# Transformer block: RWKV and gated-delta mixing, output projection, gated feed-forward

A Trainium2 kernel in raw Bass, and a series of changes to it. Each change is traced through the code, then its result is given.

The kernel processes 256 tokens of width 2048 in successive blocks, with each engine running its own instruction stream and semaphores ordering the streams. A first block normalises and transposes the input, builds masks on Pool and computes the low-rank projections. A loop over 16 units of 128 columns then mixes tokens, while weights for the next unit are loaded, split into high and low parts by ACT and DVE, and projected by PE into PSUM banks 4 to 7. Named steps count instructions per unit on one semaphore per engine, and counters such as `quantum_done`, `lo_ready` and `pass_out` guard the shared buffers. The last blocks apply the output projection and the gated feed-forward with the same split-and-multiply stream.

## The inputs

The reference program's inputs, by name, type and shape:

~~~text
x: float32 [1, 256, 2048]
norm_mix_pre: float32 [1, 2048]
norm_mix_post: float32 [1, 2048]
norm_ffn_pre: float32 [1, 2048]
norm_ffn_post: float32 [1, 2048]
w_in: float32 [1, 2048, 18912]
rwkv_mix: float32 [1, 6592]
rwkv_w0: float32 [1, 2048]
rwkv_w2: float32 [1, 96, 2048]
rwkv_a0: float32 [1, 2048]
rwkv_a2: float32 [1, 96, 2048]
rwkv_g2: float32 [1, 256, 2048]
rwkv_k_k: float32 [1, 2048]
rwkv_k_a: float32 [1, 2048]
rwkv_r_k: float32 [1, 32, 64]
rwkv_ln_w: float32 [1, 2048]
rwkv_ln_b: float32 [1, 2048]
gdn_conv_w: float32 [1, 4, 6144]
gdn_a_log: float32 [1, 16]
gdn_dt_bias: float32 [1, 16]
gdn_norm_w: float32 [1, 128]
w_out: float32 [1, 2048, 2048]
ffn_w_gate: float32 [1, 2048, 5632]
ffn_w_up: float32 [1, 2048, 5632]
ffn_w_down: float32 [1, 5632, 2048]
~~~

## The kernel

This version passes the check below. Parts that the changes do not touch are left out, as marked.

~~~python
from contextlib import ExitStack
import math
import numpy as np
import concourse.bass as bass
from concourse import mybir
F32 = mybir.dt.float32
F32R = mybir.dt.float32r
I32 = mybir.dt.int32
ALU = mybir.AluOpType
ACT = mybir.ActivationFunctionType
AX = mybir.AxisListType
P = 128
D = 2048
T = 256
NT = T // P
KC = D // P
NU = D // P
CH = 64
RH = 64
FF = 5632
FB = FF // 512
FKC = FF // P
LORA_W, LORA_A, LORA_G = 96, 96, 256
COL_LORA = 3 * D
COL_QKV = 3 * D + LORA_W + LORA_A + LORA_G
COL_Z = COL_QKV + 3 * D
COL_BETA = COL_Z + D
COL_GATE = COL_BETA + 32
NORM_EPS = 1e-6
GN_EPS = 64e-5
KAPPA = math.exp(-0.5)
PW = 384
QU = 24
QL = 16
(MIX_R, MIX_K, MIX_V, W0, A0, K_K, K_A, R_K) = range(8)
TAP = (8, 11, 16, 19)
NORM1, NORM2 = 14, 15
OMM, OKA, HW0, HA0 = 22, 25, 26, 27
NPAR = 28
# ... lines 40 to 47 left out
    def after(self, name, unit=0):
        return unit * self.n + self.names.index(name) + 1
    def step(self, name, ins):
        ins.then_inc(self.sem, self.at(name))
# ... lines 52 to 55 left out
    def step(ins):
        name = next(names)
        done.step(name, ins)
        dve.wait_ge(done.sem, done.after(name, unit))
# ... lines 60 to 65 left out
def build(nc, a, out):
    with ExitStack() as ctx:
        def sb(name, shape, dt=F32, c=ctx):
            return c.enter_context(nc.sbuf_tensor(name, shape, dt))
        def sem(name):
            return ctx.enter_context(nc.semaphore(name))
        ps = ctx.enter_context(nc.psum_tensor("ps", [P, 8, 512], F32))
# ... lines 73 to 88 left out
        mix_ctx = ctx.enter_context(ExitStack())
        def mb(name, shape, dt=F32):
            return sb(name, shape, dt, mix_ctx)
        raw = [mb(f"raw{i}", [P, 8, PW]) for i in range(3)]
        hi = [mb(f"hi{i}", [P, 2, PW], F32R) for i in range(2)]
        lo = [mb(f"lo{i}", [P, 2, PW], F32R) for i in range(2)]
        tlw = mb("tlw", [LORA_W, T])
        tla = mb("tla", [LORA_A, T])
        tlg = mb("tlg", [P, 2, T])
        bg = mb("bg", [P, NT, 2, NU])
        cum_up = mb("cum_up", [P, P])
        strict_up = mb("strict_up", [P, P])
        strict_lo = mb("strict_lo", [P, P])
        m4 = mb("m4", [P, 4, P])
        lev = mb("lev", [P, 7, P])
        ones = mb("ones", [P, 1])
        headsel = mb("headsel", [P, 2])
        eps4 = mb("eps4", [P, 4])
        st_scale = mb("st_scale", [P, 6])
        st_eps = mb("st_eps", [P, 6])
        restart = mb("restart", [P, T])
        gnw = mb("gnw", [P, P])
        def columns(j, u):
            if j == 0:
                return [u * P, D + u * P, 2 * D + u * P]
            if j == 1:
# ... lines 115 to 134 left out
        def split_lo(dve, u, q, w=PW):
# ... lines 136 to 138 left out
            nc.vector.tensor_tensor(lo[q % 2][:, :, 0:w], raw[fill % 3][:, 2 * (q % 4):2 * (q % 4) + 2, 0:w],
                                    hi[q % 2][:, :, 0:w].bitcast(F32), ALU.subtract).then_inc(lo_ready, 1)
        def project(pe, u, q, w=PW):
            base = 0 if u is None else QL + QU * u
            j = q // 8
            if q % 8 == 0:
                if u is not None:
                    pe.wait_ge(pass_out, 3 * u + 2 + (0 if j == 0 else j - 1))
            pe.wait_ge(lo_ready, base + q + 1)
            for k in range(2):
# ... lines 149 to 156 left out
            last.then_inc(quantum_done, 1)
        def pass_columns(u, j):
            return 2 + 3 * u + j + 1
        G8 = range(KC // 2)
# ... lines 161 to 196 left out
        lnb = mb("lnb", [P, P])
        def load_lora(eng, u):
            eng.dma_start(w2s[:], a["rwkv_w2"][0][:, bass.ds(u * P, P)]).then_inc(lora_in, 16)
            eng.dma_start(a2s[:], a["rwkv_a2"][0][:, bass.ds(u * P, P)]).then_inc(lora_in, 16)
        def load_gate(eng, u):
            g2 = a["rwkv_g2"][0].rearrange("(k p) n -> p k n", p=P)
            eng.dma_start(g2s[:], g2[:, :, bass.ds(u * P, P)]).then_inc(gate_in, 16)
        def load_ln(eng, u):
            for dst, src in ((lnw, "rwkv_ln_w"), (lnb, "rwkv_ln_b")):
                eng.dma_start(dst[:], a[src][0][bass.ds(u * P, P)].partition_broadcast(P)).then_inc(ln_in, 16)
        N_SMALL = 21
        with ExitStack() as c1:
# ... lines 209 to 225 left out
            with nc.Block() as block:
                @block.sync
                def _(sp):
                    sp.dma_start(xt[:], a["x"][0].rearrange("(t p) n -> p t n", p=P)).then_inc(x_in, 16)
                    def rows(v):
                        return v.rearrange("(u p) -> u p", p=P)
                    mix = a["rwkv_mix"][0]
                    vecs = [mix[0:D], mix[D:2 * D], mix[2 * D:3 * D], a["rwkv_w0"][0], a["rwkv_a0"][0],
                            a["rwkv_k_k"][0], a["rwkv_k_a"][0], a["rwkv_r_k"][0].rearrange("h n -> (h n)")]
                    for i, v in enumerate(vecs):
                        sp.dma_start(prow[0][16 * i:16 * i + 16, :], rows(v)).then_inc(small_in, 16)
                    conv = a["gdn_conv_w"][0]
                    for i in range(2):
                        sp.dma_start(prow[1][48 * i:48 * i + 48, :], rows(conv[i])).then_inc(small_in, 16)
                        sp.dma_start(prow[2][48 * i:48 * i + 48, :], rows(conv[2 + i])).then_inc(small_in, 16)
                    sp.dma_start(prow[1][96:112, :], rows(a["norm_mix_pre"][0])).then_inc(small_in, 16)
                    sp.dma_start(prow[1][112:128, :], rows(a["norm_ffn_pre"][0])).then_inc(small_in, 16)
                    with nc.allow_non_contiguous_dma(reason="a few hundred single values"):
                        for i, (c0, n) in enumerate(lora_cols):
                            sp.dma_start(lmix[0:n, i:i + 1],
                                         mix[3 * D + c0:3 * D + c0 + n].rearrange("(p a) -> p a", a=1)
                                         ).then_inc(small_in, 16)
                    sp.dma_start(alog[:], a["gdn_a_log"][0].partition_broadcast(P)).then_inc(small_in, 16)
                    sp.dma_start(dtb[:], a["gdn_dt_bias"][0].partition_broadcast(P)).then_inc(small_in, 16)
                    sp.dma_start(gnw[:], a["gdn_norm_w"][0].partition_broadcast(P)).then_inc(small_in, 16)
                    for fill in range(4):
                        j, half = fill // 2, fill % 2
                        if fill >= 3:
                            sp.wait_ge(lo_ready, 4 * fill - 8)
                        segs = ([(0, COL_LORA, P), (P, COL_LORA + P, P), (2 * P, COL_LORA + 2 * P, P)] if j == 0
                                else [(0, COL_LORA + PW, 64), (64, COL_BETA, 16), (80, COL_BETA + 16, 16)])
                        for at, col, n in segs:
                            sp.dma_start(raw[fill % 3][:, :, at:at + n],
                                         w_in3[:, 8 * half:8 * half + 8, col:col + n]
                                         ).then_inc(weights_in[fill % 3], 16)
                @block.gpsimd
                def _(pool):
                    load_lora(pool, 0)
                    load_gate(pool, 0)
                    load_ln(pool, 0)
                    made = [0]
                    def chain(ins):
                        made[0] += 1
                        ins.then_inc(masks_made, 1)
                        pool.wait_ge(masks_made, made[0])
                    def keep(tile, pattern, base, cm, op=ALU.is_ge, fill=0.0):
                        chain(nc.gpsimd.affine_select(out=tile, in_=tile, compare_op=op, fill=fill, base=base,
                                                      pattern=pattern, channel_multiplier=cm))
                    def chunks(tile):
                        return tile.rearrange("p (b j) -> p b j", j=CH)
                    chain(nc.gpsimd.memset(ident[:], 0.0))
                    keep(ident[:], [[-1, P]], 0, 1, ALU.not_equal, 1.0)
                    for tile, base in ((cum_up, 0), (strict_up, -1)):
                        chain(nc.gpsimd.memset(tile[:], 1.0))
                        keep(chunks(tile[:]), [[CH, 2], [1, CH]], base, -1)
                        keep(chunks(tile[:]), [[-CH, 2], [0, CH]], 0, 1)
                    chain(nc.gpsimd.memset(strict_lo[:], 1.0))
                    keep(chunks(strict_lo[:]), [[-CH, 2], [-1, CH]], -1, 1)
                    keep(chunks(strict_lo[:]), [[CH, 2], [0, CH]], CH - 1, -1)
                    for i in range(6):
                        m = 1 << i
                        nb = P // (2 * m)
                        v = lev[:, i, :].rearrange("p (b e j) -> p b e j", e=2, j=m)
                        chain(nc.gpsimd.memset(lev[:, i, :], 0.0))
                        chain(nc.gpsimd.memset(v[:, :, 0, :], 1.0))
                        keep(v[:, :, 0, :], [[-2 * m, nb], [0, m]], -m, 1)
                        keep(v[:, :, 0, :], [[2 * m, nb], [0, m]], 2 * m - 1, -1)
                    v = lev[:, 6, :].rearrange("p (b e) -> p b e", e=2)
                    chain(nc.gpsimd.memset(lev[:, 6, :], 0.0))
                    keep(v[:, :, 1], [[-2, P // 2]], 0, 1, ALU.not_equal, 1.0)
                    chain(nc.gpsimd.memset(ones[:], 1.0))
                    chain(nc.gpsimd.memset(headsel[:], 1.0))
                    keep(headsel[:, 0:1], [[0, 1]], RH - 1, -1)
                    keep(headsel[:, 1:2], [[0, 1]], -RH, 1)
                    chain(nc.gpsimd.memset(restart[:], 1.0))
                    chain(nc.gpsimd.memset(restart[:].rearrange("p (c j) -> p c j", j=CH)[:, :, 0:1], 0.0))
                    nc.gpsimd.memset(eps4[:, 0:2], 1e-6)
                    nc.gpsimd.memset(eps4[:, 2:4], 4e-6)
                    nc.gpsimd.memset(st_scale[:, 0:4], 1.0 / RH)
                    nc.gpsimd.memset(st_scale[:, 4:6], 1.0 / P)
                    nc.gpsimd.memset(st_eps[:, 0:4], GN_EPS)
                    nc.gpsimd.memset(st_eps[:, 4:6], NORM_EPS)
                    for i, msk in enumerate((strict_up, cum_up, strict_up, cum_up)):
                        nc.gpsimd.tensor_copy(m4[:, i, :], msk[:])
                @block.scalar
                def _(act):
                    A, D_, Pe = pre_act, pre_dve, pre_pe
                    act.wait_ge(x_in, 16)
                    for t in range(NT):
                        if t:
                            act.wait_ge(A.sem, A.after("ss0"))
                        A.step(f"ss{t}", nc.scalar.activation(junk[:], xt[:, t, :], ACT.Square,
                                                              accum_out=ss[:, t:t + 1]))
                    act.wait_ge(D_.sem, D_.after("rs10"))
                    for t in range(NT):
                        A.step(f"xs{t}", nc.scalar.activation(xt[:, t, :], xt[:, t, :], ACT.Copy,
                                                              scale=rx[:, t:t + 1]))
                    act.wait_ge(D_.sem, D_.after("par"))
                    transpose_x_act(act, A, Pe, NORM1)
                    for q in range(QL):
                        split_hi(act, None, q, PW if q < 8 else 96)
                    for j, w in ((0, PW), (1, 96)):
                        act.wait_ge(quantum_done, 8 * (j + 1))
                        for t in range(NT):
                            last = nc.scalar.activation(lp[:, t, PW * j:PW * j + w], ps[:, 4 + 2 * j + t, 0:w],
                                                        ACT.Copy)
                        last.then_inc(pass_out, 1)
                    act.wait_ge(Pe.sem, Pe.after("lora"))
                    act.wait_ge(D_.sem, D_.after("lomm3"))
# ... lines 335 to 341 left out
                    A.step("tlg", nc.scalar.activation(tlg[:], lf[:, 2:4, :], ACT.Tanh, scale=0.5))
                    act.wait_ge(pass_out, 2)
                    A.step("beta", nc.scalar.activation(bg[:, :, 0, :], lp[:, :, 448:464], ACT.Tanh, scale=0.5))
                    A.step("alog", nc.scalar.activation(alog[:], alog[:], ACT.Exp))
# ... lines 346 to 350 left out
                def _(dve):
                    A, D_, Pe = pre_act, pre_dve, pre_pe
                    def step(name, ins):
                        D_.step(name, ins)
                        dve.wait_ge(D_.sem, D_.after(name))
                    dve.wait_ge(A.sem, A.after("ss1"))
                    step("var", nc.vector.tensor_scalar(ss[:], ss[:], 1.0 / D, NORM_EPS, ALU.mult, ALU.add))
                    rsqrt(nc, dve, D_, "rs", 0, rx[:], ss[:], rt[:])
                    dve.wait_ge(Pe.sem, Pe.after("par"))
                    step("par", nc.vector.tensor_copy(par2[:, 0:352], ps[:, 0, 0:352]))
                    transpose_x_dve(dve, D_, A, NORM1)
                    for name, src, dst, num, f0, f1 in (("omm", MIX_R, OMM, 3, -1.0, 1.0), ("oka", K_A, OKA, 1, -1.0, 1.0),
                                                        ("hw0", W0, HW0, 1, 0.5, 0.0), ("ha0", A0, HA0, 1, 0.5, 0.0)):
                        step(name, nc.vector.tensor_scalar(par[:, dst:dst + num, :], par[:, src:src + num, :], f0, f1,
                                                           ALU.mult, ALU.add))
                    dve.wait_ge(small_in, 16 * N_SMALL)
                    for i, (_, n) in enumerate(lora_cols):
                        step(f"lomm{i}", nc.vector.tensor_scalar(lomm[0:n, i:i + 1], lmix[0:n, i:i + 1], -1.0, 1.0,
# ... lines 369 to 391 left out
                def _(pe):
                    A, D_, Pe = pre_act, pre_dve, pre_pe
                    pe.wait_ge(masks_made, 2)
                    pe.wait_ge(small_in, 16 * N_SMALL)
                    for i, nr in enumerate((P, P, 96)):
                        last = nc.tensor.transpose(ps[:, 0, P * i:P * i + nr], prow[i][0:nr, :], ident[0:nr, 0:nr])
                    Pe.step("par", last)
                    pe.wait_ge(D_.sem, D_.after("par"))
                    pe.wait_ge(A.sem, A.after("xs1"))
                    transpose_x_pe(pe, Pe, xt, D_)
                    pe.wait_ge(D_.sem, D_.after("lo7"))
                    for q in range(QL):
                        project(pe, None, q, PW if q < 8 else 96)
                    pe.wait_ge(pass_out, 2)
                    for i, (c0, n) in enumerate(lora_cols):
                        for t in range(NT):
                            last = nc.tensor.transpose(
                                ps[0:n, i // 2, (i % 2) * T + t * P:(i % 2) * T + (t + 1) * P],
                                lp[:, t, c0:c0 + n], ident[:])
                    Pe.step("lora", last)
        with ExitStack() as c2:
# ... lines 413 to 475 left out
            LV = range(5)
            CN = range(T // CH)
# ... lines 478 to 497 left out
            A, V, E, G = (Steps(act_sem, act_names), Steps(dve_sem, dve_names), Steps(pe_sem, pe_names),
                          Steps(pool_sem, pool_names))
            def cols(t):
                return slice(t * P, (t + 1) * P)
            def half(tile, m, odd):
                return tile.rearrange("p a (b e j) -> p a b e j", e=2, j=m)[:, :, :, odd, :]
            def half1(tile, m, odd):
                return tile.rearrange("p (b e j) -> p b e j", e=2, j=m)[:, :, odd, :]
            def mix_pe(pe, u, more):
                q_at = [0]
                def fill(n):
                    if more:
                        for _ in range(n):
                            project(pe, u + 1, q_at[0])
                            q_at[0] += 1
                def after(steps, name):
                    pe.wait_ge(steps.sem, steps.after(name, u))
                def mm(o, l, r, start=True, stop=True):
                    return nc.tensor.matmul(o, l, r, start=start, stop=stop, skip_group_check=True)
                pe.wait_ge(A.sem, u * A.n)
                pe.wait_ge(pass_out, pass_columns(u, 0))
                for i in range(3):
                    for t in range(NT):
                        last = nc.tensor.transpose(ps[:, i // 2, (i % 2) * T + t * P:(i % 2) * T + (t + 1) * P],
                                                   pu[:, t, i * P:(i + 1) * P], ident[:])
                E.step("tr1", last)
                pe.wait_ge(pass_out, pass_columns(u, 1))
                for i in range(3):
                    for t in range(NT):
                        last = nc.tensor.transpose(ps[:, 2 + i // 2, (i % 2) * T + t * P:(i % 2) * T + (t + 1) * P],
                                                   pu[:, t, PW + i * P:PW + (i + 1) * P], ident[:])
                E.step("tr2", last)
                fill(3)
                pe.wait_ge(lora_in, 32 * u + 32)
                after(V, "sk")
                mm(ps[:, 0, 0:T], w2s[:], tlw[:])
# ... lines 534 to 646 left out
                E.step("mT", last)
            def take_out(act, u, j, mixing):
                act.wait_ge(quantum_done, QL + QU * u + 8 * (j + 1))
                if mixing is not None:
                    who, name = ((E, "tr1"), (E, "tr2"), (V, "gb"))[j]
                    act.wait_ge(who.sem, who.after(name, mixing))
                for t in range(NT):
                    last = nc.scalar.activation(pu[:, t, j * PW:(j + 1) * PW], ps[:, 4 + 2 * (j % 2) + t, 0:PW],
                                                ACT.Copy)
                last.then_inc(pass_out, 1)
            def mix_act(act, u, more):
                q_at = [0]
# ... lines 659 to 665 left out
                def after(steps, name):
                    act.wait_ge(steps.sem, steps.after(name, u))
                def fn(name, o, i, f=ACT.Copy, **kw):
                    A.step(name, nc.scalar.activation(o, i, f, **kw))
                act.wait_ge(pass_out, pass_columns(u, 2))
                fn("gates", thg, pu[:, :, 2 * PW:3 * PW], ACT.Tanh, scale=0.5)
                fill(3)
# ... lines 673 to 685 left out
                after(V, "kx")
                fn("sqk", sq[:, 0, :], kk[:], ACT.Square)
                fn("tq", th[:].rearrange("p (a b) -> p a b", a=3), qkv[:], ACT.Tanh, scale=0.5)
                after(V, "cex")
                fn("wex", wex[:], wex[:], ACT.Exp, scale=-KAPPA)
                fn("winv", winv[:], cum[:], ACT.Exp, scale=KAPPA)
                fn("winc", winc[:], cum[:], ACT.Exp, scale=-KAPPA)
                after(V, "silu")
                fn("sqq", sq[:, 1:3, :], qkv[:, 0:2, :], ACT.Square)
                fill(4)
                after(E, "rows")
                fn("egr", egr[:], ps[:, 3, 0:T], ACT.Exp)
                fn("ege", ege[:].rearrange("p a b -> p (a b)"), ps[:, 3, T:T + 4], ACT.Exp)
                after(V, "dl1")
                fn("edt", dd[:, :, 0, :], dd[:, :, 0, :], ACT.Exp)
                fn("edl", dd[:, :, 1, :], dd[:, :, 1, :], ACT.Exp, scale=-1.0)
                after(V, "rr")
                for h in range(2):
                    hp = slice(RH * h, RH * h + RH)
                    fn(f"ah{h}", arh[hp, h, :, :], ar[hp, :, :])
                fill(1)
# ... lines 707 to 717 left out
                for c in CN:
# ... lines 719 to 724 left out
                    after(E, f"c2_{c}")
                    fn(f"un{c}", un[b][rb, :], ps[rb, 2, 0:P], scale=-1.0)
                    after(E, f"c4_{c}")
                    fn(f"y{c}", yy[rb, t, :], ps[rb, 2, P:2 * P])
                    fn(f"o{c}", oo[rb, t, :], ps[rb, 3, P:2 * P])
                fill(3)
                after(V, "yc")
                fn("ysq", sq[:, 0, :], yy[:].rearrange("p a b -> p (a b)"), ACT.Square)
                after(A, "o3")
                fn("osq", sq[:, 1, :], oo[:].rearrange("p a b -> p (a b)"), ACT.Square)
                if more:
                    take_out(act, u + 1, 2, u)
                after(E, "mT")
                fn("mT", mixT[:, bass.ds(u, 1), :], ps[:, 1:2, 0:T])
            def mix_dve(dve, u, more):
                q_at = [0]
                def fill(n):
                    if more:
                        for _ in range(n):
                            split_lo(dve, u + 1, q_at[0])
                            q_at[0] += 1
                def after(steps, name):
                    dve.wait_ge(steps.sem, steps.after(name, u))
                def done(name):
                    after(V, name)
                def tt(name, o, x, y, op=ALU.mult):
                    V.step(name, nc.vector.tensor_tensor(o, x, y, op))
# ... lines 752 to 919 left out
                after(E, "gate")
                done("ybv")
                tt("yg", yy[:], yy[:], ps[:, 0, 0:T].rearrange("p (a b) -> p a b", a=NT))
                done("yg")
                tt("yga", yy[:], yy[:], ga[:])
                after(G, "ogb")
                done("yga")
                tt("mix", yy[:], yy[:], oo[:], ALU.add)
            def mix_pool(pool, u, more):
                def after(steps, name):
                    pool.wait_ge(steps.sem, steps.after(name, u))
                    pool.wait_ge(masks_made, 2)
                def tt(name, o, x, y, op=ALU.mult):
                    G.step(name, nc.gpsimd.tensor_tensor(o, x, y, op))
                after(E, "tr1")
                G.step("za", nc.gpsimd.memset(yb[0][:], 0.0))
                G.step("zb", nc.gpsimd.memset(yb[1][:], 0.0))
                G.step("up", nc.gpsimd.tensor_copy(up[:].unsqueeze(2), par[:, :, bass.ds(u, 1)]))
                for t in range(NT):
                    last = nc.gpsimd.tensor_copy(ub[:, t, :].unsqueeze(2), bg[:, t, :, bass.ds(u, 1)])
                G.step("ub", last)
                after(G, "ub")
                G.step("uh", nc.gpsimd.tensor_scalar(uh[:].unsqueeze(2), ub[:, :, 0:1], 0.5, None, ALU.mult))
                if more:
                    after(E, "norms")
                    load_lora(pool, u + 1)
                after(A, "edl")
                for t in range(NT):
                    tt(f"dm{t}", dm[:, t, 0:2, :], dd[:, t, 0:1, :].to_broadcast([P, 2, P]), m4[:, 0:2, :])
                tt("dml", dm[:, :, 2, :], dd[:, :, 1, :], strict_lo[:].unsqueeze(1).to_broadcast([P, NT, P]))
                after(A, "v")
                for b in range(2):
                    rb = slice(CH * b, CH * b + CH)
                    after(G, ("dml", "vp0")[b])
                    G.step(f"vp{b}", nc.gpsimd.tensor_copy(vp[b][rb, :, :], vt[rb, :, :]))
                after(G, "vp1")
                after(V, "bon")
                tt("bv", bv[:].rearrange("p t (h j) -> p t h j", h=2), vt[:].rearrange("p t (h j) -> p t h j", h=2),
                   bon[:].unsqueeze(3).to_broadcast([P, NT, 2, RH]))
                pool.wait_ge(ln_in, 32 * u + 32)
                after(G, "bv")
                tt("bvb", bv[:], bv[:], lnb[:].unsqueeze(1).to_broadcast([P, NT, P]), ALU.add)
                after(V, "l1")
                lt1 = lev[:, 6:7, :]
                tt("xtm", xt_[:, 0:4, :], tr[:, :, 0, :], lt1.to_broadcast([P, 4, P]))
                tt("xtg", xt_[:, 4:6, :], tg[:, :, 0, :], lt1.to_broadcast([P, 2, P]))
                after(G, "xtg")
                tt("xti", xt_[:], ident[:].unsqueeze(1).to_broadcast([P, 6, P]), xt_[:], ALU.subtract)
                for i in range(3):
                    after(E, f"X{i}")
                    G.step(f"z{i}", nc.gpsimd.memset(yb[i % 2][:], 0.0))
                if more:
                    after(E, "gate")
                    load_gate(pool, u + 1)
                after(V, "r10")
                tt("on", oo[:], oo[:], rs[:, 4:6].unsqueeze(2).to_broadcast([P, NT, P]))
                after(G, "on")
                tt("onw", oo[:], oo[:], gnw[:].unsqueeze(1).to_broadcast([P, NT, P]))
                after(G, "onw")
                tt("ogb", oo[:], oo[:], gb[:])
                if more:
                    after(V, "ybv")
                    load_ln(pool, u + 1)
            with nc.Block() as block:
                @block.sync
                def _(sp):
                    load_unit_weights(sp, 0)
                    with sp.Fori(1, NU) as u:
                        load_unit_weights(sp, u)
                @block.gpsimd
                def _(pool):
                    for tile in (arh, vp[0], vp[1], un[0], un[1], vn[0], vn[1], st):
                        nc.gpsimd.memset(tile[:], 0.0)
                    with pool.Fori(0, NU - 1) as u:
                        mix_pool(pool, u, True)
                    mix_pool(pool, NU - 1, False)
                @block.scalar
                def _(act):
                    for q in range(QU):
                        split_hi(act, 0, q)
                        if q in (9, 17):
                            take_out(act, 0, q // 8 - 1, None)
                    take_out(act, 0, 2, None)
                    with act.Fori(0, NU - 1) as u:
                        mix_act(act, u, True)
                    mix_act(act, NU - 1, False)
                @block.vector
                def _(dve):
                    for q in range(QU):
                        split_lo(dve, 0, q)
                    with dve.Fori(0, NU - 1) as u:
                        mix_dve(dve, u, True)
                    mix_dve(dve, NU - 1, False)
                @block.tensor
                def _(pe):
                    for q in range(QU):
                        project(pe, 0, q)
                    with pe.Fori(0, NU - 1) as u:
                        mix_pe(pe, u, True)
                    mix_pe(pe, NU - 1, False)
        mix_ctx.close()
        CB = 512
        NB = D // CB
# ... lines 1023 to 1035 left out
        def stage_hi(act, s, n, src):
            if not (isinstance(n, int) and n < 2):
                act.wait_ge(s.used, n - 1)
            nc.scalar.activation(whi[s.par][:], src, ACT.Copy).then_inc(s.hi, 1)
            s.par ^= 1
        def stage_lo(dve, s, n, src):
            dve.wait_ge(s.hi, n + 1)
            nc.vector.tensor_tensor(wlo[s.par][:], src, whi[s.par][:].bitcast(F32), ALU.subtract).then_inc(s.lo, 1)
            s.par ^= 1
        def stage_mm(pe, s, n, left_hi, left_lo, o, first, last):
            pe.wait_ge(s.lo, n + 1)
            for k in range(2):
                for t in range(NT):
# ... lines 1049 to 1051 left out
                    nc.tensor.matmul(o(t), left_hi[:, k, xs], wlo[s.par][:, k, :], start=False, stop=False,
                                     skip_group_check=True)
                    mm = nc.tensor.matmul(o(t), left_lo[:, k, xs], whi[s.par][:, k, :], start=False,
                                          stop=last and k == 1, skip_group_check=True)
            mm.then_inc(s.used, 1)
            s.par ^= 1
        post_act = [f"sq{i}" for i in range(2 * NB)]
        post_dve = ["sum", "var"] + rsqrt_names("p") + ["n0", "n1", "a0", "a1"]
        def post_norm_act(act, A, junk, used, n):
            act.wait_ge(used, n)
            for t in range(NT):
                for b in range(NB):
                    if t + b:
                        act.wait_ge(A.sem, A.after(f"sq{t * NB + b - 1}"))
                    A.step(f"sq{t * NB + b}", nc.scalar.activation(junk, ps[:, 2 * b + t, :], ACT.Square,
                                                                   accum_out=ssy[:, t, b:b + 1]))
        def post_norm_dve(dve, A, V, y, base, dst):
            def done(name):
                dve.wait_ge(V.sem, V.after(name))
            dve.wait_ge(A.sem, A.after(f"sq{2 * NB - 1}"))
            V.step("sum", nc.vector.tensor_reduce(ssx[:], ssy[:], AX.X, ALU.add))
            done("sum")
            V.step("var", nc.vector.tensor_scalar(ssx[:], ssx[:], 1.0 / D, NORM_EPS, ALU.mult, ALU.add))
# ... lines 1075 to 1084 left out
        with ExitStack() as c3:
# ... lines 1086 to 1088 left out
            S = Stream("out")
            x1_in, row_in = sem("x1_in"), sem("row_in")
            A = Steps(sem("out_act"), ["xh"] + post_act + ["ss0", "ss1", "xs0", "xs1"] + [f"hi{g}" for g in G8])
            V = Steps(sem("out_dve"), ["xl"] + post_dve + ["v2"] + rsqrt_names("q") + [f"lo{g}" for g in G8])
            E = Steps(sem("out_pe"), [f"x{g}" for g in G8])
            w3 = a["w_out"][0].rearrange("(kc p) n -> p kc n", p=P)
            QB = KC // 2
            def quantum(q):
                return wr[:, (q // 2) % 4, 2 * (q % 2):2 * (q % 2) + 2, :]
            with nc.Block() as block:
                @block.sync
                def _(sp):
                    def load(b, i):
                        sp.dma_start(wr[:, i, :, :], w3[:, 4 * i:4 * i + 4, bass.ds(b * CB, CB)]
                                     ).then_inc(S.landed[i], 16)
                    for i in range(4):
                        load(0, i)
                    sp.dma_start(x1[:], a["x"][0].rearrange("(t p) n -> p t n", p=P)).then_inc(x1_in, 16)
                    sp.dma_start(row[:], a["norm_mix_post"][0].partition_broadcast(P)).then_inc(row_in, 16)
                    with sp.Fori(1, NB) as b:
                        for i in range(4):
                            sp.wait_ge(S.lo, b * QB + 2 * i + 2 - QB)
                            load(b, i)
                @block.scalar
                def _(act):
                    S.par = 0
                    A.step("xh", nc.scalar.activation(xh[:], keep[:], ACT.Copy))
                    def block_hi(b):
                        for q in range(QB):
                            if q % 2 == 0:
                                act.wait_ge(S.landed[q // 2], b * 16 + 16)
                            stage_hi(act, S, b * QB + q, quantum(q))
                    block_hi(0)
                    with act.Fori(1, NB) as b:
                        block_hi(b)
                    post_norm_act(act, A, junk[:, 0:CB], S.used, NB * QB)
                    for t in range(NT):
                        act.wait_ge(V.sem, V.after(f"a{t}"))
                        if t:
                            act.wait_ge(A.sem, A.after("ss0"))
                        A.step(f"ss{t}", nc.scalar.activation(junk[:], x2[:, t, :], ACT.Square,
                                                              accum_out=ssx[:, t:t + 1]))
                    act.wait_ge(V.sem, V.after("q10"))
                    for t in range(NT):
                        A.step(f"xs{t}", nc.scalar.activation(y1[:, t, :], x2[:, t, :], ACT.Copy,
                                                              scale=rr[:, t:t + 1]))
                    transpose_x_act(act, A, E, NORM2)
                @block.vector
                def _(dve):
                    S.par = 0
                    dve.wait_ge(A.sem, A.after("xh"))
                    V.step("xl", nc.vector.tensor_tensor(xl[:], keep[:], xh[:].bitcast(F32), ALU.subtract))
                    def block_lo(b):
                        for q in range(QB):
                            stage_lo(dve, S, b * QB + q, quantum(q))
                    with dve.Fori(0, NB) as b:
                        block_lo(b)
                    dve.wait_ge(x1_in, 16)
                    dve.wait_ge(row_in, 16)
                    post_norm_dve(dve, A, V, y1[:], x1[:], x2)
                    dve.wait_ge(A.sem, A.after("ss1"))
                    V.step("v2", nc.vector.tensor_scalar(ssx[:], ssx[:], 1.0 / D, NORM_EPS, ALU.mult, ALU.add))
                    dve.wait_ge(V.sem, V.after("v2"))
                    rsqrt(nc, dve, V, "q", 0, rr[:], ssx[:], rtm[:])
                    transpose_x_dve(dve, V, A, NORM2)
                @block.tensor
                def _(pe):
                    S.par = 0
                    pe.wait_ge(V.sem, V.after("xl"))
                    with pe.Fori(0, NB) as b:
                        for q in range(QB):
                            stage_mm(pe, S, b * QB + q, xh[:, 2 * q:2 * q + 2, :], xl[:, 2 * q:2 * q + 2, :],
                                     lambda t: ps[:, bass.ds(b * NT + t, 1), :], q == 0, q == QB - 1)
                    pe.wait_ge(A.sem, A.after("xs1"))
                    transpose_x_pe(pe, E, y1, V)
# ... lines 1164 to 1170 left out
        S = Stream("ffn")
# ... lines 1172 to 1176 left out
        A = Steps(sem("ffn_act"), post_act)
        V = Steps(sem("ffn_dve"), post_dve)
# ... lines 1179 to 1181 left out
        QF = 2 * (KC // 2)
        QD = QF * FB
        JD = FKC // 2
# ... lines 1185 to 1188 left out
        with nc.Block() as block:
            @block.sync
            def _(sp):
                def load(jb, f, first):
                    if not (first and f < 4):
                        sp.wait_ge(S.lo, jb * QF + 2 * f - 6)
                    w = wg if f < 4 else wu
                    kc = 4 * (f % 4)
                    sp.dma_start(wr[:, f % 4, :, :], w[:, kc:kc + 4, bass.ds(jb * CB, CB)]
                                 ).then_inc(S.landed[f % 4], 16)
                for f in range(8):
                    load(0, f, True)
                sp.dma_start(row[:], a["norm_ffn_post"][0].partition_broadcast(P)).then_inc(row2_in, 16)
                with sp.Fori(1, FB) as jb:
                    for f in range(8):
                        load(jb, f, False)
                def load_down(j, s, split):
                    sp.wait_ge(S.lo, split)
                    src = wd[j] if isinstance(j, int) else wd[bass.ds(j, 1)].rearrange("o p k n -> p (o k) n")
                    sp.dma_start(wr[:, 2 * s:2 * s + 2, :, :].rearrange("p k a c -> p k (a c)"), src
                                 ).then_inc(down_in[s], 16)
                load_down(0, 0, QD - 4)
                load_down(1, 1, QD)
                with sp.Fori(1, JD // 2) as jj:
                    for s in range(2):
                        load_down(jj * 2 + s, s, jj * (2 * NB) + (QD + (s + 1) * NB - 2 * NB))
                sp.wait_ge(V.sem, V.after("a1"))
                sp.dma_start(out[0].rearrange("(t p) n -> p t n", p=P), y2[:]).then_inc(result_out, 16)
                sp.wait_ge(result_out, 16)
            @block.scalar
            def _(act):
                S.par = 0
                def store(jb):
                    act.wait_ge(turned, jb + 1)
                    nc.scalar.activation(hidT[:, bass.ds(jb * 4, 4), :],
                                         ps[:, 4:6, :].rearrange("p a (k c) -> p (a k) c", c=T), ACT.Copy
                                         ).then_inc(stored, 1)
                def block_act(jb, first):
                    for q in range(QF):
                        if q % 2 == 0:
                            act.wait_ge(S.landed[(q // 2) % 4], jb * 32 + 16 * (q // 8 + 1))
                        stage_hi(act, S, jb * QF + q, quantum(q))
                        if q == 3 and not first:
                            store(jb - 1)
                        if q == 9:
                            act.wait_ge(S.used, jb * QF + QF // 2)
                            nc.scalar.activation(tg_[:], ps[:, 0:2, :], ACT.Tanh, scale=0.5).then_inc(tanh_done, 1)
                block_act(0, True)
                with act.Fori(1, FB) as jb:
                    block_act(jb, False)
                store(FB - 1)
                def down_act(j, s, n, landed):
                    if not isinstance(j, int):
                        act.wait_ge(S.used, n - NB)
                    nc.scalar.activation(hh[s][:], hidT[:, bass.ds(j * 2, 2), :], ACT.Copy).then_inc(left_hi, 1)
                    act.wait_ge(down_in[s], landed)
                    for b in range(NB):
                        stage_hi(act, S, n + b, down_quantum(s, b))
                act.wait_ge(stored, FB)
                for s in range(2):
                    down_act(s, s, QD + NB * s, 16)
                with act.Fori(1, JD // 2) as jj:
                    for s in range(2):
                        down_act(jj * 2 + s, s, jj * (2 * NB) + (QD + NB * s), jj * 16 + 16)
                post_norm_act(act, A, tg_[:, 0, :], S.used, QD + NB * JD)
            @block.vector
            def _(dve):
                S.par = 0
                def hidden(jb):
                    dve.wait_ge(S.used, jb * QF + QF)
                    if not (isinstance(jb, int) and jb == 0):
                        dve.wait_ge(turned, jb)
                    nc.vector.scalar_tensor_tensor(hid[:], gg[:], 0.5, ps[:, 2:4, :], ALU.mult, ALU.mult
                                                   ).then_inc(hidden_done, 1)
                def block_dve(jb, first):
                    for q in range(QF):
                        stage_lo(dve, S, jb * QF + q, quantum(q))
                        if q == 1 and not first:
                            dve.wait_ge(gate_done, jb)
                            hidden(jb - 1)
                        if q == 9:
                            dve.wait_ge(tanh_done, jb + 1)
                            nc.vector.scalar_tensor_tensor(gg[:], tg_[:], 1.0, ps[:, 0:2, :], ALU.add, ALU.mult
                                                           ).then_inc(gate_done, 1)
                block_dve(0, True)
                with dve.Fori(1, FB) as jb:
                    block_dve(jb, False)
                dve.wait_ge(gate_done, FB)
                hidden(FB - 1)
                def down_dve(j, s, n):
                    dve.wait_ge(left_hi, j + 1)
                    nc.vector.tensor_tensor(hl[s][:], hidT[:, bass.ds(j * 2, 2), :], hh[s][:].bitcast(F32),
                                            ALU.subtract).then_inc(left_lo, 1)
                    for b in range(NB):
                        stage_lo(dve, S, n + b, down_quantum(s, b))
                for s in range(2):
                    down_dve(s, s, QD + NB * s)
                with dve.Fori(1, JD // 2) as jj:
                    for s in range(2):
                        down_dve(jj * 2 + s, s, jj * (2 * NB) + (QD + NB * s))
                dve.wait_ge(row2_in, 16)
                post_norm_dve(dve, A, V, y2[:], x2, y2[:])
# ... lines 1291 to 1327 left out
_INS = ["x", "norm_mix_pre", "norm_mix_post", "norm_ffn_pre", "norm_ffn_post", "w_in", "rwkv_mix", "rwkv_w0",
        "rwkv_w2", "rwkv_a0", "rwkv_a2", "rwkv_g2", "rwkv_k_k", "rwkv_k_a", "rwkv_r_k", "rwkv_ln_w", "rwkv_ln_b",
        "gdn_conv_w", "gdn_a_log", "gdn_dt_bias", "gdn_norm_w", "w_out", "ffn_w_gate", "ffn_w_up", "ffn_w_down"]
def kernel(**inputs):
# ... lines 1332 to 1335 left out
    for name in _INS:
        v = np.ascontiguousarray(inputs[name])
        arrays[f"in_{name}"] = v
        aps[name] = nc.dram_tensor(f"in_{name}", v.shape, mybir.dt.from_np(v.dtype), kind="ExternalInput").ap()
    out = nc.dram_tensor("out_x", (1, T, D), F32, kind="ExternalOutput").ap()
# ... lines 1341 to 1344 left out
~~~

## The check

Each version is built for the chip and then run in the instruction-level simulator with its race detector on. The run must end, and the outputs must be finite and agree with the reference within bounds. A version can fail by a data race (a PSUM bank conflict among them), a semaphore race, a deadlock, NaN or inf, wrong values, a read of memory that it has not written, or a refusal by the build. The simulator fills memory that was never written with NaN and refuses most reads of bytes that still belong to an earlier tile.

## Change 1, to the kernel above

~~~diff
--- before.py
+++ after.py
@@ -928,7 +928,6 @@
             def mix_pool(pool, u, more):
                 def after(steps, name):
                     pool.wait_ge(steps.sem, steps.after(name, u))
-                    pool.wait_ge(masks_made, 2)
                 def tt(name, o, x, y, op=ALU.mult):
                     G.step(name, nc.gpsimd.tensor_tensor(o, x, y, op))
                 after(E, "tr1")
~~~

The change deletes `pool.wait_ge(masks_made, 2)` from the local `after` of `mix_pool`, leaving only the wait on the named step. Two things are to be checked: whether `masks_made` has already reached 2 whenever `mix_pool` runs, and whether the remaining wait on `steps.sem` orders every Pool instruction after the producers of what it reads, masks such as `m4` and `lev` included.

In the first Pool block every `chain` call adds 1 to `masks_made` and then runs `pool.wait_ge(masks_made, made[0])`. The printed calls come to 2 for `ident`, 6 for `cum_up` and `strict_up`, 3 for `strict_lo`, 26 for `lev`, 1 for `ones`, 3 for `headsel` and 2 for `restart`, which is 43. Pool itself passes the wait for 43 before its `m4` copies, and `mix_pool` follows later in the same stream. A wait for 2 there never holds Pool.

`ident`, `strict_lo` and `lev` are among the 43, so their writes were waited for. The four `m4` copies carry no increment, so the deleted line never covered them. They write all 128 partitions and `dm{t}` reads all 128; what orders the two is the same as before the change.

Inputs from other engines stay behind named steps: `dd` behind `after(A, "edl")`, `vt` behind `after(A, "v")`, `bon` behind `after(V, "bon")`. The half-height `vp{b}` copies keep their waits on `dml`, `vp0` and `vp1`. No order is lost.

Verdict: it passes the check.

Result: the version passed the check.

## Change 2, on top of change 1

~~~diff
--- before.py
+++ after.py
@@ -240,14 +240,6 @@
                         sp.dma_start(prow[2][48 * i:48 * i + 48, :], rows(conv[2 + i])).then_inc(small_in, 16)
                     sp.dma_start(prow[1][96:112, :], rows(a["norm_mix_pre"][0])).then_inc(small_in, 16)
                     sp.dma_start(prow[1][112:128, :], rows(a["norm_ffn_pre"][0])).then_inc(small_in, 16)
-                    with nc.allow_non_contiguous_dma(reason="a few hundred single values"):
-                        for i, (c0, n) in enumerate(lora_cols):
-                            sp.dma_start(lmix[0:n, i:i + 1],
-                                         mix[3 * D + c0:3 * D + c0 + n].rearrange("(p a) -> p a", a=1)
-                                         ).then_inc(small_in, 16)
-                    sp.dma_start(alog[:], a["gdn_a_log"][0].partition_broadcast(P)).then_inc(small_in, 16)
-                    sp.dma_start(dtb[:], a["gdn_dt_bias"][0].partition_broadcast(P)).then_inc(small_in, 16)
-                    sp.dma_start(gnw[:], a["gdn_norm_w"][0].partition_broadcast(P)).then_inc(small_in, 16)
                     for fill in range(4):
                         j, half = fill // 2, fill % 2
                         if fill >= 3:
@@ -258,11 +250,19 @@
                             sp.dma_start(raw[fill % 3][:, :, at:at + n],
                                          w_in3[:, 8 * half:8 * half + 8, col:col + n]
                                          ).then_inc(weights_in[fill % 3], 16)
+                    with nc.allow_non_contiguous_dma(reason="a few hundred single values"):
+                        for i, (c0, n) in enumerate(lora_cols):
+                            sp.dma_start(lmix[0:n, i:i + 1],
+                                         mix[3 * D + c0:3 * D + c0 + n].rearrange("(p a) -> p a", a=1)
+                                         ).then_inc(small_in, 16)
+                    sp.dma_start(alog[:], a["gdn_a_log"][0].partition_broadcast(P)).then_inc(small_in, 16)
+                    sp.dma_start(dtb[:], a["gdn_dt_bias"][0].partition_broadcast(P)).then_inc(small_in, 16)
+                    sp.dma_start(gnw[:], a["gdn_norm_w"][0].partition_broadcast(P)).then_inc(small_in, 16)
+                    load_lora(sp, 0)
+                    load_gate(sp, 0)
+                    load_ln(sp, 0)
                 @block.gpsimd
                 def _(pool):
-                    load_lora(pool, 0)
-                    load_gate(pool, 0)
-                    load_ln(pool, 0)
                     made = [0]
                     def chain(ins):
                         made[0] += 1
@@ -312,8 +312,6 @@
                     A, D_, Pe = pre_act, pre_dve, pre_pe
                     act.wait_ge(x_in, 16)
                     for t in range(NT):
-                        if t:
-                            act.wait_ge(A.sem, A.after("ss0"))
                         A.step(f"ss{t}", nc.scalar.activation(junk[:], xt[:, t, :], ACT.Square,
                                                               accum_out=ss[:, t:t + 1]))
                     act.wait_ge(D_.sem, D_.after("rs10"))
@@ -949,9 +947,7 @@
                 after(A, "v")
                 for b in range(2):
                     rb = slice(CH * b, CH * b + CH)
-                    after(G, ("dml", "vp0")[b])
                     G.step(f"vp{b}", nc.gpsimd.tensor_copy(vp[b][rb, :, :], vt[rb, :, :]))
-                after(G, "vp1")
                 after(V, "bon")
                 tt("bv", bv[:].rearrange("p t (h j) -> p t h j", h=2), vt[:].rearrange("p t (h j) -> p t h j", h=2),
                    bon[:].unsqueeze(3).to_broadcast([P, NT, 2, RH]))
@@ -1060,8 +1056,6 @@
             act.wait_ge(used, n)
             for t in range(NT):
                 for b in range(NB):
-                    if t + b:
-                        act.wait_ge(A.sem, A.after(f"sq{t * NB + b - 1}"))
                     A.step(f"sq{t * NB + b}", nc.scalar.activation(junk, ps[:, 2 * b + t, :], ACT.Square,
                                                                    accum_out=ssy[:, t, b:b + 1]))
         def post_norm_dve(dve, A, V, y, base, dst):
@@ -1123,8 +1117,6 @@
                     post_norm_act(act, A, junk[:, 0:CB], S.used, NB * QB)
                     for t in range(NT):
                         act.wait_ge(V.sem, V.after(f"a{t}"))
-                        if t:
-                            act.wait_ge(A.sem, A.after("ss0"))
                         A.step(f"ss{t}", nc.scalar.activation(junk[:], x2[:, t, :], ACT.Square,
                                                               accum_out=ssx[:, t:t + 1]))
                     act.wait_ge(V.sem, V.after("q10"))
~~~

The change moves the later `small_in` loads behind the weight fills, moves the first `load_lora`, `load_gate` and `load_ln` to `sp`, and drops several same-engine waits. Two things are to be checked: whether `small_in` can reach `16 * N_SMALL` without anything queued behind `sp`'s wait on `lo_ready`, and whether consecutive activations writing `junk` are ordered without the waits on `A.sem`.

`N_SMALL` is 21, so PE's `pe.wait_ge(small_in, 16 * N_SMALL)` needs 336. Ahead of the fills `sp` now issues 8 + 4 + 2 = 14 of these loads, worth 224; the other 7 stand behind `sp.wait_ge(lo_ready, 4 * fill - 8)`, which asks for 4 at `fill` 3. `lo_ready` rises in `split_lo` on DVE, whose stream first waits for PE's `par`, and PE posts `par` only after 336. The circle `sp`, DVE, PE, `sp` is closed, a deadlock.

That stall shows only once all streams are parked. ACT's opening needs just `act.wait_ge(x_in, 16)`, fed by the first DMA `sp` issues. Then `ss0` writes all of `junk[:]`, and `ss1` writes the same `junk[:]`.

With `act.wait_ge(A.sem, A.after("ss0"))` deleted, nothing between them waits for the first write to complete. The ScalarE page says back-to-back ACTIVATEs overlap by about 93 ns, so the second can start before the first has completed. The sums go to separate columns of `ss`, and no printed line reads `junk`; the detector's rule is broken all the same: two unordered writes of `junk`, a data race.

Verdict: it fails with a data race.

Result: the version failed with a data race.

~~~text
RaceCondition: Single-core race (core 0)
WRITE(junk) without proper synchronization with prior op WRITE(junk) which is Activation instruction #1, but this WRITE is only synchronized with Activation instructions through #0.
Prior Instruction I-197 : ACT Activation wait:S[x_in]>=16 out=[dt.float32@junk_set:[[2048, 128], [1, 2048]], dt.float32@ss_set:[[2, 128], [1, 1]]] in=[dt.float32@xt_set:[[4096, 128], [1, 2048]], 0, 1, 0] func=ActivationFunctionType.Square  update:S[pre_act]++1
Current Instruction I-198 : ACT Activation out=[dt.float32@junk_set:[[2048, 128], [1, 2048]], dt.float32@ss_set+1:[[2, 128], [1, 1]]] in=[dt.float32@xt_set+2048:[[4096, 128], [1, 2048]], 0, 1, 0] func=ActivationFunctionType.Square  update:S[pre_act]++1
~~~

## Change 3, to the kernel above

~~~diff
--- before.py
+++ after.py
@@ -951,7 +951,7 @@
                 for b in range(2):
                     rb = slice(CH * b, CH * b + CH)
                     after(G, ("dml", "vp0")[b])
-                    G.step(f"vp{b}", nc.gpsimd.tensor_copy(vp[b][rb, :, :], vt[rb, :, :]))
+                    tt(f"vp{b}", vp[b][rb, :, :], vt[rb, :, :], ones[rb, :].unsqueeze(1).to_broadcast([CH, NT, P]))
                 after(G, "vp1")
                 after(V, "bon")
                 tt("bv", bv[:].rearrange("p t (h j) -> p t h j", h=2), vt[:].rearrange("p t (h j) -> p t h j", h=2),
~~~

The change replaces the Pool `tensor_copy` of `vt` into `vp[b]` by a `tt` multiply with a broadcast of `ones`. Two things are to be checked: whether the broadcast view of `ones[rb, :]` matches `vp[b][rb, :, :]` in shape and partitions and reads 1.0 throughout, and whether each `vp{b}` step still advances the Pool step semaphore once, in the listed order.

`ones[rb, :]` covers 64 partitions by 1 element; `unsqueeze(1)` makes it [64, 1, 1] and `to_broadcast([CH, NT, P])` makes it [64, 2, 128]. `vt` is split elsewhere as `"p t (h j) -> p t h j"` with `NT` = 2 and 2 × 64 = 128, so `vt[rb, :, :]` is [64, 2, 128], the shape the replaced copy already wrote into `vp[b][rb, :, :]`. All three operands use the same `rb`, partitions 0 to 63 and then 64 to 127. `chain(nc.gpsimd.memset(ones[:], 1.0))` fills every partition, and Pool waits on `masks_made` right after it. GPSIMD's ordinary elementwise path computes in fp32, where a product with 1.0 returns `vt` unchanged.

`tt` passes its one instruction to `G.step(name, ...)`, and `step` attaches one `then_inc` to it. The names remain `vp0` and `vp1` in the same positions, so every later count keeps its meaning.

`after(G, ("dml", "vp0")[b])` still separates each half-height instruction from the Pool work before it, and `after(G, "vp1")` separates the last from `bv`. The wait on `masks_made` covers the added read of `ones`, and `after(A, "v")` still precedes the reads of `vt`.

Verdict: it passes the check.

Result: the version passed the check.

## Change 4, on top of change 3

This one passes the check and is taken as given; later changes start from it.

~~~diff
--- before.py
+++ after.py
@@ -102,6 +102,7 @@
         m4 = mb("m4", [P, 4, P])
         lev = mb("lev", [P, 7, P])
         ones = mb("ones", [P, 1])
+        halves = mb("halves", [P, 1])
         headsel = mb("headsel", [P, 2])
         eps4 = mb("eps4", [P, 4])
         st_scale = mb("st_scale", [P, 6])
@@ -248,6 +249,9 @@
                     sp.dma_start(alog[:], a["gdn_a_log"][0].partition_broadcast(P)).then_inc(small_in, 16)
                     sp.dma_start(dtb[:], a["gdn_dt_bias"][0].partition_broadcast(P)).then_inc(small_in, 16)
                     sp.dma_start(gnw[:], a["gdn_norm_w"][0].partition_broadcast(P)).then_inc(small_in, 16)
+                    load_lora(sp, 0)
+                    load_gate(sp, 0)
+                    load_ln(sp, 0)
                     for fill in range(4):
                         j, half = fill // 2, fill % 2
                         if fill >= 3:
@@ -260,9 +264,6 @@
                                          ).then_inc(weights_in[fill % 3], 16)
                 @block.gpsimd
                 def _(pool):
-                    load_lora(pool, 0)
-                    load_gate(pool, 0)
-                    load_ln(pool, 0)
                     made = [0]
                     def chain(ins):
                         made[0] += 1
@@ -294,6 +295,7 @@
                     chain(nc.gpsimd.memset(lev[:, 6, :], 0.0))
                     keep(v[:, :, 1], [[-2, P // 2]], 0, 1, ALU.not_equal, 1.0)
                     chain(nc.gpsimd.memset(ones[:], 1.0))
+                    chain(nc.gpsimd.memset(halves[:], 0.5))
                     chain(nc.gpsimd.memset(headsel[:], 1.0))
                     keep(headsel[:, 0:1], [[0, 1]], RH - 1, -1)
                     keep(headsel[:, 1:2], [[0, 1]], -RH, 1)
@@ -521,7 +523,6 @@
                         last = nc.tensor.transpose(ps[:, i // 2, (i % 2) * T + t * P:(i % 2) * T + (t + 1) * P],
                                                    pu[:, t, i * P:(i + 1) * P], ident[:])
                 E.step("tr1", last)
-                pe.wait_ge(pass_out, pass_columns(u, 1))
                 for i in range(3):
                     for t in range(NT):
                         last = nc.tensor.transpose(ps[:, 2 + i // 2, (i % 2) * T + t * P:(i % 2) * T + (t + 1) * P],
@@ -694,6 +695,8 @@
                 fn("sqq", sq[:, 1:3, :], qkv[:, 0:2, :], ACT.Square)
                 fill(4)
                 after(E, "rows")
+                if more:
+                    load_lora(act, u + 1)
                 fn("egr", egr[:], ps[:, 3, 0:T], ACT.Exp)
                 fn("ege", ege[:].rearrange("p a b -> p (a b)"), ps[:, 3, T:T + 4], ACT.Exp)
                 after(V, "dl1")
@@ -733,9 +736,13 @@
                 after(A, "o3")
                 fn("osq", sq[:, 1, :], oo[:].rearrange("p a b -> p (a b)"), ACT.Square)
                 if more:
-                    take_out(act, u + 1, 2, u)
+                    after(E, "gate")
+                    load_gate(act, u + 1)
                 after(E, "mT")
                 fn("mT", mixT[:, bass.ds(u, 1), :], ps[:, 1:2, 0:T])
+                if more:
+                    load_ln(act, u + 1)
+                    take_out(act, u + 1, 2, u)
             def mix_dve(dve, u, more):
                 q_at = [0]
                 def fill(n):
@@ -928,21 +935,21 @@
             def mix_pool(pool, u, more):
                 def after(steps, name):
                     pool.wait_ge(steps.sem, steps.after(name, u))
-                    pool.wait_ge(masks_made, 2)
                 def tt(name, o, x, y, op=ALU.mult):
                     G.step(name, nc.gpsimd.tensor_tensor(o, x, y, op))
+                def clear(name, tile):
+                    eye = ident[:].unsqueeze(1).to_broadcast([P, 6, P])
+                    tt(name, tile[:], eye, eye, ALU.subtract)
                 after(E, "tr1")
-                G.step("za", nc.gpsimd.memset(yb[0][:], 0.0))
-                G.step("zb", nc.gpsimd.memset(yb[1][:], 0.0))
-                G.step("up", nc.gpsimd.tensor_copy(up[:].unsqueeze(2), par[:, :, bass.ds(u, 1)]))
+                clear("za", yb[0])
+                clear("zb", yb[1])
+                tt("up", up[:].unsqueeze(2), par[:, :, bass.ds(u, 1)], ones[:].unsqueeze(1).to_broadcast([P, NPAR, 1]))
                 for t in range(NT):
-                    last = nc.gpsimd.tensor_copy(ub[:, t, :].unsqueeze(2), bg[:, t, :, bass.ds(u, 1)])
+                    last = nc.gpsimd.tensor_tensor(ub[:, t, :].unsqueeze(2), bg[:, t, :, bass.ds(u, 1)],
+                                                   ones[:].unsqueeze(1).to_broadcast([P, 2, 1]), ALU.mult)
                 G.step("ub", last)
                 after(G, "ub")
-                G.step("uh", nc.gpsimd.tensor_scalar(uh[:].unsqueeze(2), ub[:, :, 0:1], 0.5, None, ALU.mult))
-                if more:
-                    after(E, "norms")
-                    load_lora(pool, u + 1)
+                tt("uh", uh[:], ub[:, :, 0], halves[:].to_broadcast([P, NT]))
                 after(A, "edl")
                 for t in range(NT):
                     tt(f"dm{t}", dm[:, t, 0:2, :], dd[:, t, 0:1, :].to_broadcast([P, 2, P]), m4[:, 0:2, :])
@@ -967,19 +974,13 @@
                 tt("xti", xt_[:], ident[:].unsqueeze(1).to_broadcast([P, 6, P]), xt_[:], ALU.subtract)
                 for i in range(3):
                     after(E, f"X{i}")
-                    G.step(f"z{i}", nc.gpsimd.memset(yb[i % 2][:], 0.0))
-                if more:
-                    after(E, "gate")
-                    load_gate(pool, u + 1)
+                    clear(f"z{i}", yb[i % 2])
                 after(V, "r10")
                 tt("on", oo[:], oo[:], rs[:, 4:6].unsqueeze(2).to_broadcast([P, NT, P]))
                 after(G, "on")
                 tt("onw", oo[:], oo[:], gnw[:].unsqueeze(1).to_broadcast([P, NT, P]))
                 after(G, "onw")
                 tt("ogb", oo[:], oo[:], gb[:])
-                if more:
-                    after(V, "ybv")
-                    load_ln(pool, u + 1)
             with nc.Block() as block:
                 @block.sync
                 def _(sp):
~~~

## Change 5, on top of change 4

~~~diff
--- before.py
+++ after.py
@@ -516,13 +516,13 @@
                     pe.wait_ge(steps.sem, steps.after(name, u))
                 def mm(o, l, r, start=True, stop=True):
                     return nc.tensor.matmul(o, l, r, start=start, stop=stop, skip_group_check=True)
-                pe.wait_ge(A.sem, u * A.n)
-                pe.wait_ge(pass_out, pass_columns(u, 0))
+                pe.wait_ge(pass_out, pass_columns(u, 2))
                 for i in range(3):
                     for t in range(NT):
                         last = nc.tensor.transpose(ps[:, i // 2, (i % 2) * T + t * P:(i % 2) * T + (t + 1) * P],
                                                    pu[:, t, i * P:(i + 1) * P], ident[:])
                 E.step("tr1", last)
+                pe.wait_ge(pass_out, pass_columns(u, 1))
                 for i in range(3):
                     for t in range(NT):
                         last = nc.tensor.transpose(ps[:, 2 + i // 2, (i % 2) * T + t * P:(i % 2) * T + (t + 1) * P],
~~~

The change replaces the opening waits of `mix_pe` on `A.sem` and the first column pass by one on `pass_columns(u, 2)`, and adds a `pass_columns(u, 1)` wait before `tr2`. Two things are to be checked: whether that `pass_out` count implies `act` has finished the previous unit's reads of `ps`, and whether it can be reached without work that PE issues only after the wait.

In the version it starts from, `mix_act` ends with `fn("mT", mixT[:, bass.ds(u, 1), :], ps[:, 1:2, 0:T])`, then `load_ln(act, u + 1)`, then `take_out(act, u + 1, 2, u)`. `pass_columns(u, 2)` is 3u + 5: two passes of the first block, then three per unit, the last being that `take_out`. The PSUM page makes ScalarE's queue strict FIFO and an attached increment a completion signal, so unit u-1's `mT` and the ACT reads of `ps` before it precede the count. `tr1` with `i` = 2 overwrites bank 1, columns 0 to 255, which `mT` read. The replaced waits asked for less: unit u-1's ACT steps and 3u + 3.

That `take_out` needs `quantum_done` at 16 + 24u + 24 and, for u > 0, `gb` of unit u-1. Unit u's `project` calls stand in `mix_pe` of unit u-1, or for u = 0 in the loop before `pe.Fori`, ahead of the wait. `E.step("mT", last)`, which ACT's `mT` needs, ends that same call. `after` in `mix_dve` names steps of its own unit, so `gb` needs nothing from PE's unit u. The added wait for 3u + 4 is then already met.

Verdict: it passes the check.

Result: the version passed the check.
